# A change to a kernel

A Trainium2 kernel in raw Bass. Each change is traced through the code before it is run; then its result is given, and at the end why.

## The inputs

From the reference program:

~~~python
D_MODEL = 1024
BATCH = 1
SEQ = 256
DEPTH = 2
N_A = DEPTH // 2
N_B = DEPTH - N_A
H_A = 4
DK_A = D_MODEL // H_A
DV_A = 2 * DK_A
WIDTH_A = H_A * DV_A
CHUNK = 128
ROPE_BASE_A = 10000.0
H_B = 16
QK_NOPE = 128
QK_ROPE = 64
V_HEAD = 128
Q_LORA = 768
KV_LORA = 512
WIDTH_B = H_B * V_HEAD
Q_BLOCK = 128
ROPE_BASE_B = 10000.0
IN_A = H_A * DK_A * 2 + WIDTH_A + WIDTH_A
IN_B = Q_LORA + WIDTH_B
DEEPNORM_ALPHA = (2.0 * DEPTH) ** 0.25
DEEPNORM_BETA = (8.0 * DEPTH) ** -0.25
DEPTH_2 = 1
CHUNK_2 = 64
D_RNN = 1024
RNN_BLOCKS = 16
RNN_BLOCK_DIM = D_RNN // RNN_BLOCKS
CONV_WIDTH = 4
LRU_C = 8.0
N_HEADS = 16
N_KV_HEADS = 4
HEAD_DIM = 64
D_ATTN = N_HEADS * HEAD_DIM
D_KV = N_KV_HEADS * HEAD_DIM
IDX_HEADS = 8
IDX_DIM = 64
TOPK_MAX = 256
D_FF = 4 * D_MODEL
N_BRANCHES = 2
EPS = 1e-6
SPLITS = (D_RNN, D_RNN, D_ATTN, D_KV, D_KV, IDX_HEADS * IDX_DIM, IDX_DIM, IDX_HEADS, N_BRANCHES * D_MODEL)
_drawn_inputs = setup_inputs
def setup_inputs(seed=0):
    out = dict(first_inputs(seed))
    for name, value in second_inputs(seed + 1).items():
        if name != "x":
            out[name + "_2"] = value
    return out
def setup_inputs(seed=0):
    import zlib
    import numpy as np
    out = dict(_drawn_inputs(seed))
    spreads = {}
    factors = {'b_q_norm': 8.0,
     'kv_norm': 8.0,
     'norm1_w_2': 3.254,
     'rg_ba_2': 8.0,
     'rg_bx_2': 8.0,
     'q_norm_w_2': 8.0,
     'k_norm_w_2': 8.0,
     'idx_k_norm_w_2': 4.378,
     'gate_b_2': 8.0,
     'norm2_w_2': 3.208}
    for name, (base, spread) in spreads.items():
        noise = np.random.default_rng([zlib.crc32(name.encode()), seed]).standard_normal(out[name].shape)
        drawn = base * np.exp(spread * noise) if base else spread * noise
        out[name] = __import__('jax').numpy.asarray(drawn.astype(out[name].dtype))
    for name, factor in factors.items():
        out[name] = (out[name] * factor).astype(out[name].dtype)
    return out
~~~

## The kernel

This version passes the check below. Parts that the changes do not touch are left out, as marked.

~~~python
import numpy as np
import concourse.bass as bass
from concourse import mybir
F32 = mybir.dt.float32
F32R = mybir.dt.float32r
ACT = mybir.ActivationFunctionType
ALU = mybir.AluOpType
AX = mybir.AxisListType
P = 128
D = 1024
S = 256
NT = S // P
KD = D // P
HA, DKA, DVA = 4, 256, 512
WA = HA * DVA
HB, NOPE, ROPE, VH = 16, 128, 64, 128
QL, KVL = 768, 512
SCALE_B = float(NOPE + ROPE) ** -0.5
ALPHA = 4.0 ** 0.25
DOWN = KVL + 2 * ROPE
QC, KC = NOPE + ROPE, NOPE + VH
DR, HC, HKV, DC = 1024, 16, 4, 64
IH, ID = 8, 64
TOPK = 64
CH = 64
DFF = 4096
SCALE_C = float(DC) ** -0.5
IDX_SCALE = (float(ID) ** -0.5) * (float(IH) ** -0.5)
NH = HC + HKV + 1
COLUMNS = ("b_q_norm", "kv_norm", "norm1_w_2", "rg_ba_2", "rg_bx_2", "rg_lambda_2", "conv_b_2", "gate_b_2", "norm2_w_2")
COLUMNS_C = (("norm1_w_2", 8), ("norm2_w_2", 8), ("rg_ba_2", 8), ("rg_bx_2", 8), ("rg_lambda_2", 8), ("conv_b_2", 8),
             ("conv_w_2", 32), ("gate_b_2", 16), ("head_norms", 3))
RING = 4
SLOT = 2048
WARM = (20, 36)
AHEAD = 3
U_RET, U_AOUT, U_QLAT, U_DOWN, U_PAIR, U_BOUT = 0, 24, 32, 36, 40, 72
U_QKVI, U_RNNX, U_MAIN, U_OATTN, U_WOUT, U_FFIN, U_FFOUT, U_END = 80, 88, 92, 108, 112, 116, 132, 148
LO_ON_POOL = (92, 94)
TURN = {"x": 0, "a": 4, "qlat": 8, "lat": 11, "h": 13, "ya": 17, "res": 21}
ROOT = {"ret": 0, "ln0": 4, "qlat": 6, "lat": 7, "ln1": 8, "rms": 10, "heads": 11}
SEMAPHORES = (
    *(f"w_landed{r}" for r in range(RING)), "w_hi", "w_lo", "w_lo_pool", "w_used",
    "x_in0", "x_in1", "ident_in", "ropeA_in", "decay_in", "lnw0_in", "lnw1_in", "tablesB_in", "columns_in", "kw_in",
    "rgw_in", "out0", "out1",
    "v_own", "a_own", "g_own",
    "turned", "turned_hi", "turned_lo", "rs_var", "rs_std",
    "a_raw", "a_sin", "a_rope", "a_scored", "a_sm", "a_v0", "a_v1", "a_inner", "a_o", "a_gate", "a_gated0", "a_gated1",
    "a_oturned", "a_oT_hi", "a_oT_lo",
    "o_prod", "ln_shift", "ln_scaled", "ln_t0", "ln_t1",
    "b_squared", "b_qlat", "b_lat", "b_xr", "b_rotated", "b_kr", "b_gate", "b_scored", "b_pmax", "b_masked", "b_pexp", "b_p",
    "b_pturned", "b_pT", "b_valued", "b_og", "b_oT_hi", "b_oT_lo", "b_qn", "b_cos", "b_sin", "b_qr", "b_kn", "b_v",
    "c_sq", "c_total", "c_h0", "c_h1", "c_drain_a", "c_drain_v", "c_kw_hi", "c_kw_lo", "c_sp_in", "c_sp_exp", "c_zeros",
    "c_ikw_mm", "c_ikw", "c_heads_v", "c_heads_g", "c_conv0", "c_conv", "small_mm", "small_read", "ix_acc", "selected",
    "rec_ix", "rec_exp", "rec_root", "rec_sum", "rec_u", "rec_scan", "rec_y", "rec_yhi", "rec_ylo", "gelu", "g_tanh",
# ... lines 56 to 59 left out
    def __init__(self, engine, sem):
        self.engine, self.sem, self.n = engine, sem, 0
    def mark(self, instruction):
        instruction.then_inc(self.sem, 1)
        self.n += 1
    def wait(self):
        self.engine.wait_ge(self.sem, self.n)
def lo_count(u):
    return u + 1 - sum(n <= u for n in LO_ON_POOL)
def wait_lo(k, engine, u):
    if u in LO_ON_POOL:
        engine.wait_ge(k.s["w_lo_pool"], LO_ON_POOL.index(u) + 1)
    else:
        engine.wait_ge(k.s["w_lo"], lo_count(u))
class Kernel:
    def __init__(self, nc, d, out):
        self.nc, self.d, self.out = nc, d, out
        self.T, self.V, self.A, self.G, self.SP = nc.tensor, nc.vector, nc.scalar, nc.gpsimd, nc.sync
        self.s = {name: nc.alloc_semaphore(name) for name in SEMAPHORES}
        self.v_own = Order(self.V, self.s["v_own"])
        self.a_own = Order(self.A, self.s["a_own"])
        self.g_own = Order(self.G, self.s["g_own"])
        self.ps = nc.alloc_psum_tensor("ps", [P, 8, 512], F32)
        self.top = (nc.sbuf_base + 31) // 32 * 32
        self.at = {}
        place_shared(self)
        place_retention(self)
        place_latent(self)
        place_hybrid(self)
    def place(self, name, shape, dtype=F32, at=None):
        at = self.top if at is None else at
        size = int(np.prod(shape[1:])) * 4
        t = self.nc.alloc_sbuf_tensor_at(name, shape, dtype, offset=at)
        self.top = at + (size + 31) // 32 * 32
        if self.top > self.nc.sbuf_usable_end:
            raise ValueError(f"{name} ends {self.top - self.nc.sbuf_usable_end} bytes after the SBUF")
        self.at[name] = at
        return t
def place_shared(k):
    k.raw = [k.place(f"w_raw{r}", [P, SLOT]) for r in range(RING)]
    k.hi = k.place("w_hi_ring", [P, RING, SLOT], F32R)
    k.lo = k.place("w_lo_ring", [P, RING, SLOT], F32R)
    k.res = k.place("res", [P, NT, D])
    k.xT = [k.place("xT_hi", [P, KD, S], F32R), k.place("xT_lo", [P, KD, S], F32R)]
    k.st = k.place("st", [P, NT, 2, 6])
    k.mv = k.place("mv", [P, NT, 2])
    norms = k.place("norms", [P, 4, NT])
    k.rs, k.shift = norms[:, 0, :], norms[:, 3, :]
    k.tmp = [norms[:, 1 + n, :] for n in range(2)]
    k.ident = k.place("ident", [P, P])
    k.phase = k.top
def place_retention(k):
    k.a_oT = [k.place("a_oT_hi", [P, WA // P, S], F32R, at=k.phase), k.place("a_oT_lo", [P, WA // P, S], F32R)]
    k.a_raw = k.place("a_qk_raw", [P, 4, S])
    k.a_tcos = k.place("a_tcos", [P, 4, S])
    k.a_tsin = k.place("a_tsin", [P, 4, S])
    k.a_qk = k.place("a_qk", [P, 4, S])
    k.a_sm = k.place("a_scores", [P, 3 * P])
    k.a_v = k.place("a_v", [P, NT, DVA])
    k.a_g = k.place("a_gate", [P, NT, DVA])
    k.a_o = k.place("a_o", [P, NT, DVA])
    k.a_st = k.place("a_stats", [P, NT, 6])
    k.a_mv = k.place("a_mv", [P, NT, 2])
    k.a_rs = k.place("a_rs", [P, NT])
    k.a_tmp = [k.place(f"a_tmp{n}", [P, NT])[:, :] for n in range(2)]
    k.a_rope = k.place("ropeA", [P, 2, S])
    k.a_decay = k.place("decay", [P, HA, 3 * P])
    k.lnw = [k.place("lnw0", [P, 2, D])]
def place_latent(k):
    k.b_oT = [k.place("b_oT_hi", [P, HB, S], F32R, at=k.phase), k.place("b_oT_lo", [P, HB, S], F32R)]
    k.b_rope, k.b_rot, k.b_mask = (k.place(n, s) for n, s in (("ropeB", [P, 2, S]), ("rotB", [P, P]), ("maskB", [P, 3 * P])))
    k.b_qnorm, k.b_kvnorm = k.place("qnorm", [P, QL // P]), k.place("kvnorm", [P, KVL // P])
    end = k.top
    k.b_lat = k.place("b_lat", [P, NT, KVL], at=k.phase)
    k.b_qlat = k.place("b_qlat", [P, NT, QL])
    k.b_junk = k.place("b_junk", [P, 4, 512])
    k.top = end
    k.b_qlatT = [k.place("b_qlatT_hi", [P, QL // P, S], F32R), k.place("b_qlatT_lo", [P, QL // P, S], F32R)]
    k.b_latT = [k.place("b_latT_hi", [P, KVL // P, S], F32R), k.place("b_latT_lo", [P, KVL // P, S], F32R)]
    k.b_kr = k.place("b_kr", [P, 2, S])
    k.b_qn, k.b_kn = k.place("b_qn", [P, 2, 2, S]), k.place("b_kn", [P, 2, 2, S])
    k.b_v, k.b_gate = k.place("b_v", [P, 2, NT, 2 * VH]), k.place("b_gate", [P, 2, 2, S])
    k.b_qr, k.b_p, k.b_pT = (k.place(n, [P, 2, c]) for n, c in (("b_qr", S), ("b_p", 3 * P), ("b_pT", 3 * P)))
    k.b_xr, k.b_xc, k.b_xs = (k.place(n, [P, S]) for n in ("b_xr", "b_xc", "b_xs"))
    k.b_og = k.place("b_og", [P, 2, S])
    few = k.place("b_few", [P, 5, 2, 2])
    k.b_sq, k.b_sq2, k.b_nmax, k.b_sums, k.b_rsum = (few[:, n, :, :] for n in range(5))
    k.lnw.append(k.place("lnw1", [P, 2, D], at=k.at["ropeB"]))
def place_hybrid(k):
    k.top = k.phase
    k.c_qk = k.place("c_qk", [P, NT, D + 256])
    k.c_v = k.place("c_v", [P, NT, 256])
    k.c_iq = k.place("c_iq", [P, NT, IH * ID])
    k.c_qT = k.place("c_qT", [P, KD, S])
    k.c_kz = k.place("c_kz", [P, HKV, S])
    k.c_iqT = k.place("c_iqT", [P, IH // 2, S])
    k.c_ikz = k.place("c_ikz", [P, 2, S])
    k.c_isc = k.place("c_isc", [P, NT, S])
    k.c_xc = k.place("c_xc", [P, KD, S])
    k.c_ig = k.place("c_ig", [P, KD, S])
    k.c_aa = k.place("c_aa", [P, KD, S])
    k.c_gel = k.place("c_gel", [P, KD, S])
    k.c_rgw = k.place("c_rgw", [P, 2, KD, P])
    k.c_g0 = k.place("c_g0", [P, KD, S])
    k.c_ikw = k.place("c_ikw", [P, NT, 2 * ID + IH])
    columns = k.place("c_columns", [P, sum(n for _, n in COLUMNS_C)])
    k.c_columns, k.vec, at = columns, {}, 0
    for name, n in COLUMNS_C:
        k.vec[name], at = columns[:, at:at + n], at + n
    lam = k.place("c_lam", [P, 6, 8])
    k.c_hlam8, k.c_nlam8, k.c_lam = lam[:, 0, :], lam[:, 1, :], [lam[:, 3 + n, :] for n in range(3)]
    k.c_hs, k.c_hr, *k.c_ht = (k.place(n, [P, NT, NH]) for n in ("c_hs", "c_hr", "c_ht0", "c_ht1"))
    few = k.place("c_few", [P, 54])
    k.c_squares = few[:, 0:4].rearrange("p (b t) -> p b t", b=2)
    k.c_m8 = few[:, 4:20].rearrange("p (t n) -> p t n", t=NT)
    k.c_cnt = few[:, 20:22]
    k.c_smx, k.c_ssum = (few[:, n:n + 8].rearrange("p (q r) -> p q r", q=2) for n in (22, 30))
    k.c_inverse = few[:, 38:54].rearrange("p (g q r) -> p g q r", g=2, q=2)
    k.c_rr = k.place("c_rr", [P, KD, S], at=k.at["c_qk"])
    k.c_ya = k.place("c_ya", [P, NT, D], at=k.at["c_qk"])
    k.c_rl = k.place("c_rl", [P, 2, 3 * P], at=k.at["c_iq"])
    k.c_wk = k.place("c_wk", [P, NT, S], at=k.at["c_iq"])
    k.c_eqs = k.place("c_eqs", [P, NT, S])
    k.c_ones = k.place("c_ones", [P, S], at=k.at["c_iqT"])
    k.c_cum = k.place("c_cum", [P, NT, S])
    k.c_pT = k.place("c_pT", [P, 4, 3 * P], at=k.at["c_iqT"])
    k.c_h = k.place("c_h", [P, NT, D], at=k.at["c_xc"])
    k.c_kw_raw = k.place("c_kw_raw", [P, KD, 2 * ID + IH], at=k.at["c_ig"])
    k.c_kw = [k.place(f"c_kw_{n}", [P, KD, 2 * ID + IH], F32R) for n in ("hi", "lo")]
    k.c_junk = k.place("c_junk", [P, NT, D], at=k.at["c_gel"])
    k.c_yT = [k.place("c_yT_hi", [P, KD, S], F32R, at=k.at["c_xc"]), k.place("c_yT_lo", [P, KD, S], F32R)]
    k.c_p = k.place("c_p", [P, 4, 3 * P], at=k.at["c_aa"])
    k.c_g1 = k.place("c_g1", [P, KD, S], at=k.at["c_rgw"])
    k.c_fT = [k.place("c_fT_hi", [P, DFF // P, S], F32R, at=k.phase), k.place("c_fT_lo", [P, DFF // P, S], F32R)]
    k.c_fr = k.place("c_fr", [P, 4, 2, S])
    k.c_junk2 = k.place("c_junk2", [P, NT, D], at=k.phase)
def load(k, u, src):
    if u >= RING:
        wait_lo(k, k.SP, u - RING)
    k.SP.dma_start(k.raw[u % RING][:, 0:src.shape[-1]], src).then_inc(k.s[f"w_landed{u % RING}"], 16)
def sp_program(k):
    d, s = k.d, k.s
    for b in range(2):
        cols = slice(b * 512, (b + 1) * 512)
        k.SP.dma_start(k.res[:, :, cols], d["x"][0][:, cols].rearrange("(t p) n -> p t n", p=P)).then_inc(s[f"x_in{b}"], 16)
    for h in range(HA):
        for n in range(6):
            load(k, U_RET + 6 * h + n, d["a_w_in"][h, n])
    sp_output(k, U_AOUT, d["a_w_out"])
    for n in range(4):
        load(k, U_QLAT + n, d["b_w_qlat"][n // 2, n % 2])
    for n in range(4):
        load(k, U_DOWN + n, d["kv_w_down"][0, n])
    for pair in range(HB // 2):
        u = U_PAIR + 4 * pair
        load(k, u, d["b_w_gate"][pair])
# ... lines 216 to 239 left out
def sp_output(k, u, w):
    for n in range(6):
        load(k, u + n, w[n // 3, n % 3])
    for b in range(2):
        load(k, u + 6 + b, w[b, 3])
def mm3(k, out, lhs, rhs, start, stop):
    (lh, ll), (rh, rl) = lhs, rhs
    k.T.matmul(out, lh, rh, start=start, stop=False, skip_group_check=True)
    k.T.matmul(out, lh, rl, start=False, stop=False, skip_group_check=True)
    return k.T.matmul(out, ll, rh, start=False, stop=stop, skip_group_check=True)
def weights(k, u, nk, cols):
    wait_lo(k, k.T, u)
    return [z[:, u % RING, 0:nk * cols].rearrange("p (k n) -> p k n", k=nk) for z in (k.hi, k.lo)]
def token_major(k, u, xT, k0, nk, cols, outs, first, last, ready=None):
    wh, wl = weights(k, u, nk, cols)
    for n in range(nk):
        if ready is not None and n % 2 == 0:
            k.T.wait_ge(k.s["turned_lo"], ready + (k0 + n) // 2 + 1)
        for t in range(NT):
            x = tuple(z[:, k0 + n, t * P:(t + 1) * P] for z in xT)
            m = mm3(k, outs[t], x, (wh[:, n, :], wl[:, n, :]), first and n == 0, last and n == nk - 1)
    m.then_inc(k.s["w_used"], 1)
def feature_major(k, u, xT, nk, cols, outs, ready=None):
    wh, wl = weights(k, u, nk, cols)
    for part in (range(0, nk // 2), range(nk // 2, nk)):
        for c, out in enumerate(outs):
            for n in part:
                if ready is not None and c == 0 and n % 2 == 0:
                    k.T.wait_ge(k.s["turned_lo"], ready + n // 2 + 1)
                w = tuple(z[:, n, c * P:(c + 1) * P] for z in (wh, wl))
                m = mm3(k, out, w, tuple(z[:, n, :] for z in xT), n == 0 and c % 2 == 0, n == nk - 1)
    m.then_inc(k.s["w_used"], 1)
def halves(*banks):
    return [b[:, n * S:(n + 1) * S] for b in banks for n in range(2)]
def keep_warm(k, products):
    for _ in range(products):
        k.T.matmul(k.ps[:, 7, :], k.xT[0][:, 0, 0:P], k.xT[0][:, 0:2, :].rearrange("p k s -> p (k s)"),
                   start=True, stop=True, skip_group_check=True)
def pe_turn_pair(k, name, pair, src, bank):
    for n in range(2):
        for t in range(NT):
            m = k.T.transpose(bank[:, (2 * n + t) * P:(2 * n + t + 1) * P], src(t, 2 * pair + n), k.ident[:, :])
    m.then_inc(k.s["turned"], 1)
def pe_program(k):
    T, s, ps = k.T, k.s, k.ps
    T.wait_ge(s["ident_in"], 16)
    for n in range(4):
        T.wait_ge(s[f"x_in{n // 2}"], 16)
        pe_turn_pair(k, "x", n, lambda t, c: k.res[:, t, c * P:(c + 1) * P], ps[:, 4 + n, :])
    for h in range(HA):
        pe_retention(k, h)
    pe_output(k, 0, U_AOUT, k.a_oT, pe_retention_hooks(k))
    keep_warm(k, WARM[0])
    for n in range(4):
        T.wait_ge(s["ln_t0"], n // 2 + 1)
        T.wait_ge(s["ln_t1"], n // 2 + 1)
# ... lines 296 to 303 left out
def pe_retention(k, h):
    T, s, ps = k.T, k.s, k.ps
# ... lines 306 to 323 left out
    for e, cols in enumerate((slice(0, 2 * P), slice(2 * P, 3 * P))):
# ... lines 325 to 330 left out
    if h:
        T.wait_ge(s["a_oT_lo"], 2 * h)
    token_major(k, u + 4, k.xT, 0, 4, 512, g_out, True, False)
    T.wait_ge(s["a_sm"], h + 1)
# ... lines 335 to 337 left out
    T.matmul(ps[:, 7, :], k.a_sm[:, P:2 * P], k.a_v[:, 0, :], start=True, stop=False)
    T.matmul(ps[:, 7, :], k.a_sm[:, 2 * P:3 * P], k.a_v[:, 1, :], start=False, stop=True).then_inc(s["a_inner"], 1)
    token_major(k, u + 5, k.xT, 4, 4, 512, g_out, False, True)
def pe_turn_head(k, h, banks):
    for n in range(2):
        b = k.ps[:, banks[n], :]
        for c in range(2):
            for t in range(NT):
                m = k.T.transpose(b[:, (2 * c + t) * P:(2 * c + t + 1) * P], k.a_o[:, t, (2 * n + c) * P:(2 * n + c + 1) * P],
                                  k.ident[:, :])
        m.then_inc(k.s["a_oturned"], 1)
def pe_retention_hooks(k):
    T, s = k.T, k.s
    def first():
        T.wait_ge(s["a_oT_lo"], 2 * (HA - 1))
        T.wait_ge(s["a_raw"], 2 * HA)
        T.wait_ge(s["a_sm"], HA)
    def gates_read():
        T.wait_ge(s["a_gate"], HA)
    def last_head():
        T.wait_ge(s["a_gated0"], HA)
        T.wait_ge(s["a_gated1"], HA)
        pe_turn_head(k, HA - 1, (4, 5))
    def last_split():
        T.wait_ge(s["a_oT_lo"], 2 * HA)
    return {0: [first], 3: [gates_read], 5: [last_head], 6: [last_split]}
def pe_output(k, layer, u, oT, hooks):
# ... lines 365 to 372 left out
    for t in range(NT):
        for b in range(2):
            for n in range(4):
                x = tuple(z[:, 12 + n, t * P:(t + 1) * P] for z in oT)
                m = mm3(k, k.ps[:, 2 * b + t, :], x, tuple(z[:, n, :] for z in w[b]), False, n == 3)
            m.then_inc(k.s["o_prod"] if t == 0 else k.s["w_used"], 1)
def pe_latents(k):
    T, s, ps = k.T, k.s, k.ps
# ... lines 381 to 399 left out
    T, s, ps, par = k.T, k.s, k.ps, pair % 2
# ... lines 401 to 409 left out
    for q, cols in enumerate((slice(0, P), slice(P, 3 * P))):
# ... lines 411 to 414 left out
def pe_turn_p(k, pair, h):
    T, s, i = k.T, k.s, 2 * pair + h
    T.wait_ge(s["b_p"], i + 1)
    if i:
        T.wait_ge(s["b_pT"], i)
    for n in range(3):
        m = T.transpose(k.ps[:, 6, n * P:(n + 1) * P], k.b_p[:, h, n * P:(n + 1) * P], k.ident[:, :])
    m.then_inc(s["b_pturned"], 1)
def pe_values(k, pair, h):
    T, s, par, i = k.T, k.s, pair % 2, 2 * pair + h
    T.wait_ge(s["b_pT"], i + 1)
    if pair:
        T.wait_ge(s["b_og"], pair)
    out, cols = k.ps[:, 7, h * S:(h + 1) * S], slice(h * VH, (h + 1) * VH)
    T.matmul(out, k.b_v[:, par, 0, cols], k.b_pT[:, h, 0:2 * P], start=h == 0, stop=False, skip_group_check=True)
    T.matmul(out[:, P:2 * P], k.b_v[:, par, 1, cols], k.b_pT[:, h, 2 * P:3 * P], start=False, stop=True,
             skip_group_check=True).then_inc(s["b_valued"], 1)
def pe_pair(k, pair):
    T, s, ps = k.T, k.s, k.ps
# ... lines 434 to 437 left out
    if pair == 0:
        T.wait_ge(s["b_xr"], 1)
        T.matmul(ps[:, 7, 0:S], k.b_rot[:, :], k.b_xr[:, :], start=True, stop=True).then_inc(s["b_rotated"], 1)
        T.wait_ge(s["b_lat"], 1)
        for n in range(2):
# ... lines 443 to 474 left out
    T.wait_ge(s["b_xr"], pair + 2)
    T.matmul(ps[:, 2, S:2 * S], k.b_rot[:, :], k.b_xr[:, :], start=True, stop=True).then_inc(s["b_rotated"], 1)
    if pair:
        pe_turn_p(k, pair - 1, 1)
        pe_values(k, pair - 1, 0)
        pe_values(k, pair - 1, 1)
def pe_attention_hooks(k):
    T, s, last = k.T, k.s, HB // 2 - 1
    def banks_read():
        T.wait_ge(s["b_gate"], last + 1)
        T.wait_ge(s["b_qn"], last + 1)
    def outputs_split():
        T.wait_ge(s["b_oT_lo"], last)
    def keys_read():
        T.wait_ge(s["b_sin"], last + 1)
        T.wait_ge(s["b_kn"], last + 1)
    def last_split():
        T.wait_ge(s["b_oT_lo"], last + 1)
    return {0: [banks_read],
            1: [lambda: pe_scores(k, last, 0)],
# ... lines 495 to 498 left out
QCOLS = (slice(0, P), slice(P, 3 * P))
def pe_small_bank(k, i):
    if i >= 4:
        k.T.wait_ge(k.s["small_read"], i - 3)
    return k.ps[:, 4 + i % 4, :]
def pe_to_features(k, i, name, t0):
    bank = pe_small_bank(k, i)
    for n in range(1 if name == "ik" else 2):
        for t in range(NT):
            tile = {"q": t0 + n, "k": D // P + n, "iq": t0 + n, "ik": 0}[name]
            src = {"q": k.c_qk, "k": k.c_qk, "iq": k.c_iq, "ik": k.c_ikw}[name][:, t, tile * P:(tile + 1) * P]
            m = k.T.transpose(bank[:, (2 * n + t) * P:(2 * n + t + 1) * P], src, k.ident[:, :])
    m.then_inc(k.s["small_mm"], 1)
def pe_index_scores(k, i, hd):
    bank = pe_small_bank(k, i)
    for q, cols in enumerate(QCOLS):
        m = k.T.matmul(bank[:, cols], k.c_iqT[:, hd // 2, q * P:(q + 1) * P], k.c_ikz[:, hd % 2, 0:(q + 1) * P],
                       start=q == 0, stop=True, skip_group_check=True)
    m.then_inc(k.s["small_mm"], 1)
def pe_recurrence_gates(k, i, n):
    bank = pe_small_bank(k, i)
    k.T.matmul(bank[:, 0:S], k.c_rgw[:, 0, n, :], k.c_xc[:, n, :], start=True, stop=True, skip_group_check=True)
    k.T.matmul(bank[:, S:2 * S], k.c_rgw[:, 1, n, :], k.c_xc[:, n, :], start=False, stop=True,
               skip_group_check=True).then_inc(k.s["small_mm"], 1)
def pe_attention_scores(k, g):
    T, s, ps = k.T, k.s, k.ps
# ... lines 525 to 536 left out
    T, s, ps = k.T, k.s, k.ps
# ... lines 538 to 549 left out
def pe_attention_values(k, g):
    T, s, ps = k.T, k.s, k.ps
    T.wait_ge(s["pt_in"], 4 * (g + 1))
    if g:
        T.wait_ge(s["c_out"], g)
    for q in range(NT):
        for r in range(4):
            o = ps[:, 7, (4 * q + r) * DC:(4 * q + r + 1) * DC]
            for n in range(q + 1):
                m = T.matmul(o, k.c_pT[:, r, (q + n) * P:(q + n + 1) * P], k.c_v[:, n, g * DC:(g + 1) * DC],
                             start=q == 0 and r == 0, stop=n == q, skip_group_check=True)
    m.then_inc(s["val_mm"], 1)
def pe_hybrid(k):
    T, s, ps = k.T, k.s, k.ps
# ... lines 564 to 636 left out
    T, s, ps = k.T, k.s, k.ps
# ... lines 638 to 648 left out
def act_hi(k, u):
    if u >= U_END:
        return
    k.A.wait_ge(k.s[f"w_landed{u % RING}"], 16 * (u // RING + 1))
    if u >= RING:
        k.A.wait_ge(k.s["w_used"], u - RING + 1)
    k.A.activation(k.hi[:, u % RING, :], k.raw[u % RING][:, :], ACT.Copy).then_inc(k.s["w_hi"], 1)
def act_turned(k, name, pair, bank, hi, weight=None):
    k.A.wait_ge(k.s["turned"], TURN[name] + pair + 1)
    if weight is None:
        k.A.activation(hi[:, 2 * pair:2 * pair + 2, :], bank.rearrange("p (k s) -> p k s", k=2), ACT.Copy).then_inc(
            k.s["turned_hi"], 1)
        return
    for n in range(2):
        tile = 2 * pair + n
        m = k.A.activation(hi[:, tile, :], bank[:, n * S:(n + 1) * S], ACT.Copy, scale=weight[:, tile:tile + 1])
    m.then_inc(k.s["turned_hi"], 1)
def act_root(k, i, tmp):
    k.A.wait_ge(k.s["rs_var"], i + 1)
    k.A.activation(tmp[1], tmp[0], ACT.Sqrt).then_inc(k.s["rs_std"], 1)
def act_dma(k, sem, dst, src):
    k.A.dma_start(dst, src).then_inc(k.s[sem], 16)
def act_program(k):
    A, s, d, ps = k.A, k.s, k.d, k.ps
# ... lines 673 to 687 left out
    act_hi(k, U_AOUT + 6 + AHEAD)
    A.wait_ge(s["a_oT_lo"], 2 * HA)
    A.wait_ge(s["a_o"], HA)
    for name, dst in (("k_ropeB", k.b_rope), ("k_rotB", k.b_rot), ("k_maskB", k.b_mask), ("b_q_norm", k.b_qnorm), ("kv_norm", k.b_kvnorm)):
# ... lines 692 to 704 left out
    A, s, ps = k.A, k.s, k.ps
# ... lines 706 to 726 left out
def act_turned_head(k, h, banks):
    for n in range(2):
        k.A.wait_ge(k.s["a_oturned"], 2 * h + n + 1)
        k.A.activation(k.a_oT[0][:, 4 * h + 2 * n:4 * h + 2 * n + 2, :], k.ps[:, banks[n], :].rearrange("p (k s) -> p k s", k=2),
                       ACT.Copy).then_inc(k.s["a_oT_hi"], 1)
def act_layer_norm(k, layer):
    A, s = k.A, k.s
    act_root(k, ROOT[f"ln{layer}"], [z[:, 0:1] for z in k.tmp])
    A.wait_ge(s["ln_shift"], layer + 1)
    for b in range(2):
        r = k.res[:, 0, b * 512:(b + 1) * 512]
        A.activation(r, r, ACT.Identity, bias=k.shift[:, 0:1], scale=k.rs[:, 0:1]).then_inc(s["ln_scaled"], 1)
    act_root(k, ROOT[f"ln{layer}"] + 1, [z[:, 1:2] for z in k.tmp])
def act_latents(k):
    A, s, ps = k.A, k.s, k.ps
# ... lines 742 to 761 left out
def act_exps(k, pair, h):
    A, s, i = k.A, k.s, 2 * pair + h
    A.wait_ge(s["b_pmax"], i + 1)
    for q, cols in enumerate((slice(0, P), slice(P, 3 * P))):
        m = A.activation(k.b_p[:, h, cols], k.b_p[:, h, cols], ACT.Exp, bias=k.b_nmax[:, h, q:q + 1], accum_out=k.b_rsum[:, h, q:q + 1])
    m.then_inc(s["b_pexp"], 1)
def act_pT(k, pair, h):
    A, s, i = k.A, k.s, 2 * pair + h
    A.wait_ge(s["b_pturned"], i + 1)
    if pair:
        A.wait_ge(s["b_valued"], i - 1)
    A.activation(k.b_pT[:, h, :], k.ps[:, 6, 0:3 * P], ACT.Copy).then_inc(s["b_pT"], 1)
def act_oT(k, pair):
    k.A.wait_ge(k.s["b_og"], pair + 1)
    k.A.activation(k.b_oT[0][:, 2 * pair:2 * pair + 2, :], k.b_og[:, :, :], ACT.Copy).then_inc(k.s["b_oT_hi"], 1)
def act_pair(k, pair):
    A, s, ps, par = k.A, k.s, k.ps, pair % 2
# ... lines 779 to 802 left out
def act_attention_output(k):
# ... lines 804 to 814 left out
    act_hi(k, U_BOUT + 5 + AHEAD)
    A.wait_ge(s["b_oT_lo"], last + 1)
    for n, name in enumerate(("ln_g", "ln_b")):
        act_dma(k, "lnw1_in", k.lnw[1][:, n, :], d[name][1:2, :].broadcast_to([P, D]))
# ... lines 819 to 822 left out
def act_hybrid(k):
    A, s, ps, vec = k.A, k.s, k.ps, k.vec
    A.wait_ge(s["columns_in"], 16)
    for t, b in ((0, 0), (1, 0), (1, 1), (0, 1)):
        cols = slice(b * 512, (b + 1) * 512)
        A.wait_ge(s["ln_t1" if t else "ln_t0"], 2 + b + 1)
        m = A.activation(k.c_junk[:, t, cols], k.res[:, t, cols], ACT.Square, accum_out=k.c_squares[:, b, t:t + 1])
    m.then_inc(s["c_sq"], 1)
    act_root(k, ROOT["rms"], k.tmp)
    A.wait_ge(s["c_total"], 1)
    for b in range(2):
        cols = slice(b * 512, (b + 1) * 512)
        A.activation(k.c_h[:, 1, cols], k.res[:, 1, cols], ACT.Copy, scale=k.rs[:, 1:2]).then_inc(s["c_h1"], 1)
    for n in range(4):
        act_turned(k, "h", n, ps[:, 4 + n, :], k.xT[0], vec["norm1_w_2"])
# ... lines 838 to 881 left out
    for n in range(16):
# ... lines 883 to 904 left out
        elif n == 9:
            A.wait_ge(s["rec_y"], 1)
            A.activation(k.c_yT[0][:, :, :], k.c_gel[:, :, :], ACT.Copy).then_inc(s["rec_yhi"], 1)
        if n >= 8 and n % 2 == 0:
            act_attention_pT(k, (n - 8) // 2)
# ... lines 910 to 925 left out
    for n in range(4):
        act_hi(k, U_OATTN + n + AHEAD)
        A.wait_ge(s["mix_sum"], n + 1)
        A.activation(k.xT[0][:, 2 * n:2 * n + 2, :], k.c_g0[:, 2 * n:2 * n + 2, :], ACT.Copy, scale=0.5).then_inc(s["mix_hi"], 1)
    for n in range(4):
        act_hi(k, U_WOUT + n + AHEAD)
# ... lines 932 to 948 left out
def act_index_scores(k, i, hd):
    A, s = k.A, k.s
    A.wait_ge(s["small_mm"], i + 1)
    if hd >= 2:
        A.wait_ge(s["ix_acc"], hd - 1)
    A.activation(k.c_rl[:, hd % 2, :], k.ps[:, 4 + i % 4, 0:3 * P], ACT.Relu).then_inc(s["small_read"], 1)
def act_recurrence_gates(k, i, n):
    A, s, bank = k.A, k.s, k.ps[:, 4 + i % 4, :]
    A.wait_ge(s["small_mm"], i + 1)
    A.activation(k.c_rr[:, n, :], bank[:, 0:S], ACT.Sigmoid, bias=k.vec["rg_ba_2"][:, n:n + 1])
    A.activation(k.c_ig[:, n, :], bank[:, S:2 * S], ACT.Sigmoid, bias=k.vec["rg_bx_2"][:, n:n + 1]).then_inc(s["small_read"], 1)
def act_attention_exps(k, g):
    A, s = k.A, k.s
    A.wait_ge(s["sc_max"], g + 1)
    if g:
        A.wait_ge(s["sc_inv"], g)
    for r in range(4):
        for q, cols in enumerate(QCOLS):
            m = A.activation(k.c_p[:, r, cols], k.c_p[:, r, cols], ACT.Exp, bias=k.c_smx[:, q, r:r + 1], accum_out=k.c_ssum[:, q, r:r + 1])
    m.then_inc(s["sc_exp"], 1)
def act_attention_pT(k, g):
    A, s = k.A, k.s
    for r in range(4):
        A.wait_ge(s["pt_mm"], 4 * g + r + 1)
        if g and r == 0:
            A.wait_ge(s["val_mm"], g)
        A.activation(k.c_pT[:, r, :], k.ps[:, (2, 3, 7, 2)[r], 0:3 * P], ACT.Copy).then_inc(s["pt_in"], 1)
def act_feed_forward(k):
    A, s, ps = k.A, k.s, k.ps
# ... lines 978 to 982 left out
    for n in range(16):
# ... lines 984 to 988 left out
        A.wait_ge(s["ff_sq"], n + 1)
        A.activation(k.c_fT[0][:, 2 * n:2 * n + 2, :], k.c_fr[:, n % 4, :, :], ACT.Copy).then_inc(s["ff_hi"], 1)
    for n in range(16):
        act_hi(k, U_FFOUT + n + AHEAD)
def dve_lo(k, u):
    if u >= U_END or u in LO_ON_POOL:
        return
    k.V.wait_ge(k.s["w_hi"], u + 1)
    k.V.tensor_tensor(k.lo[:, u % RING, :], k.raw[u % RING][:, :], k.hi[:, u % RING, :].bitcast(F32), ALU.subtract).then_inc(
        k.s["w_lo"], 1)
def dve_turned(k, name, pair, bank, xT, weight=None):
    k.V.wait_ge(k.s["turned_hi"], TURN[name] + pair + 1)
    hi, lo = xT
    if weight is None:
        tiles = slice(2 * pair, 2 * pair + 2)
# ... lines 1004 to 1010 left out
    m.then_inc(k.s["turned_lo"], 1)
def dve_root(k, i, var, out, eps, tmp, scale=1.0, meanwhile=None):
    V, own = k.V, k.v_own
    V.tensor_scalar(tmp[0], var, scale, eps, ALU.mult, ALU.add).then_inc(k.s["rs_var"], 1)
    if meanwhile:
        meanwhile()
# ... lines 1017 to 1028 left out
    V, s, ps = k.V, k.s, k.ps
# ... lines 1030 to 1054 left out
    V, s, ps, own = k.V, k.s, k.ps, k.v_own
# ... lines 1056 to 1090 left out
def dve_turned_head(k, h, banks):
    for n in range(2):
        tiles = slice(4 * h + 2 * n, 4 * h + 2 * n + 2)
        k.V.wait_ge(k.s["a_oT_hi"], 2 * h + n + 1)
        k.V.tensor_tensor(k.a_oT[1][:, tiles, :], k.ps[:, banks[n], :].rearrange("p (k s) -> p k s", k=2),
                          k.a_oT[0][:, tiles, :].bitcast(F32), ALU.subtract).then_inc(k.s["a_oT_lo"], 1)
def dve_layer_norm(k, layer, u):
    V, s, own, lnw = k.V, k.s, k.v_own, k.lnw[layer]
    def add(t, b):
        r = k.res[:, t, b * 512:(b + 1) * 512]
        if t == 0:
            V.wait_ge(s["o_prod"], 2 * layer + b + 1)
        else:
            V.wait_ge(s["w_used"], u + 7 + b)
        own.mark(V.scalar_tensor_tensor(r, r, ALPHA, k.ps[:, 2 * b + t, :], ALU.mult, ALU.add))
        own.wait()
        own.mark(V.bn_stats(k.st[:, t, b, :], r))
    def root(t, meanwhile):
        own.wait()
        own.mark(V.bn_aggr(k.mv[:, t, :], k.st[:, t, :, :].rearrange("p a b -> p (a b)")))
        own.wait()
        dve_root(k, ROOT[f"ln{layer}"] + t, k.mv[:, t, 1:2], k.rs[:, t:t + 1], 1e-5, [z[:, t:t + 1] for z in k.tmp],
                 meanwhile=meanwhile)
    def centre():
        V.wait_ge(s[f"lnw{layer}_in"], 32)
        for b in range(2):
            cols = slice(b * 512, (b + 1) * 512)
            r = k.res[:, 1, cols]
            own.mark(V.scalar_tensor_tensor(r, r, k.mv[:, 1, 0:1], lnw[:, 0, cols], ALU.subtract, ALU.mult))
# ... lines 1120 to 1126 left out
        cols = slice(b * 512, (b + 1) * 512)
# ... lines 1128 to 1130 left out
    V, s, ps, own = k.V, k.s, k.ps, k.v_own
# ... lines 1132 to 1153 left out
def dve_key_rotary(k):
    V, s, ps, own = k.V, k.s, k.ps, k.v_own
    V.wait_ge(s["b_xr"], 1)
    own.mark(V.tensor_tensor(k.b_xc[:, :], k.b_xr[:, :], k.b_rope[:, 0, :], ALU.mult))
    V.wait_ge(s["b_rotated"], 1)
    own.mark(V.tensor_tensor(k.b_xs[:, :], ps[:, 7, 0:S], k.b_rope[:, 1, :], ALU.mult))
    own.wait()
    for n in range(2):
        rows = slice(n * ROPE, (n + 1) * ROPE)
        m = V.tensor_tensor(k.b_kr[rows, n, :], k.b_xc[rows, :], k.b_xs[rows, :], ALU.add)
    m.then_inc(s["b_kr"], 1)
def dve_softmax(k, pair, h):
    V, s, ps, own, i = k.V, k.s, k.ps, k.v_own, 2 * pair + h
    qcols = (slice(0, P), slice(P, 3 * P))
    V.wait_ge(s["b_scored"], i + 1)
    if pair:
        V.wait_ge(s["b_pturned"], i - 1)
    V.memset(k.b_nmax[:, h, :], 0.0)
    for q, cols in enumerate(qcols):
        m = V.tensor_tensor_reduce(out=k.b_p[:, h, cols], in0=ps[:, 5, cols], in1=k.b_mask[:, cols], scale=SCALE_B, scalar=-3.0e38,
                                   op0=ALU.add, op1=ALU.max, accum_out=k.b_sums[:, h, q:q + 1])
    m.then_inc(s["b_masked"], 1)
    V.wait_ge(s["b_masked"], i + 1)
    V.tensor_scalar(k.b_nmax[:, h, :], k.b_sums[:, h, :], -1.0, None, ALU.mult).then_inc(s["b_pmax"], 1)
    V.wait_ge(s["b_pexp"], i + 1)
    own.mark(V.reciprocal(k.b_rsum[:, h, :], k.b_rsum[:, h, :]))
    own.wait()
    for q, cols in enumerate(qcols):
        m = V.tensor_scalar(k.b_p[:, h, cols], k.b_p[:, h, cols], k.b_rsum[:, h, q:q + 1], None, ALU.mult)
    m.then_inc(s["b_p"], 1)
def dve_og(k, pair):
    V, s = k.V, k.s
    V.wait_ge(s["b_valued"], 2 * pair + 2)
    if pair:
        V.wait_ge(s["b_oT_lo"], pair)
    V.tensor_tensor(k.b_og[:, :, :], k.ps[:, 7, :].rearrange("p (h s) -> p h s", h=2), k.b_gate[:, pair % 2, :, :],
                    ALU.mult).then_inc(s["b_og"], 1)
def dve_pair(k, pair):
    V, s, ps, par = k.V, k.s, k.ps, pair % 2
# ... lines 1193 to 1212 left out
    if pair:
        V.wait_ge(s["b_qr"], pair)
    V.tensor_tensor(k.b_xs[:, :], ps[:, 2, S:2 * S], k.b_rope[:, 1, :], ALU.mult).then_inc(s["b_sin"], 1)
    V.wait_ge(s["w_used"], u + 4)
    V.tensor_copy(k.b_v[:, par, :, :], ps[:, 4, :].rearrange("p (t n) -> p t n", t=2)).then_inc(s["b_v"], 1)
def dve_attention_output(k):
    last = HB // 2 - 1
    dve_lo(k, U_BOUT + AHEAD)
    dve_lo(k, U_BOUT + 1 + AHEAD)
    dve_softmax(k, last, 0)
    dve_lo(k, U_BOUT + 2 + AHEAD)
    dve_softmax(k, last, 1)
    dve_lo(k, U_BOUT + 3 + AHEAD)
    dve_lo(k, U_BOUT + 4 + AHEAD)
    dve_og(k, last)
    dve_lo(k, U_BOUT + 5 + AHEAD)
    dve_lo(k, U_BOUT + 6 + AHEAD)
def dve_softplus8(k):
    V, own, s = k.V, k.v_own, k.s
    lam, (t, e, q) = k.vec["rg_lambda_2"], k.c_lam
    def then(instruction):
        own.mark(instruction)
        own.wait()
# ... lines 1236 to 1250 left out
def dve_hybrid(k):
    V, s, ps, own, vec = k.V, k.s, k.ps, k.v_own, k.vec
# ... lines 1253 to 1259 left out
        cols = slice(b * 512, (b + 1) * 512)
# ... lines 1261 to 1301 left out
    for n in range(16):
# ... lines 1303 to 1313 left out
        elif n == 3:
            dve_selection_bias(k)
            V.wait_ge(s["rec_ix"], 1)
            V.wait_ge(s["rec_exp"], 1)
            V.scalar_tensor_tensor(k.c_ig[:, :, :], k.c_aa[:, :, :], 1.0, k.c_ig[:, :, :], ALU.add, ALU.mult).then_inc(s["rec_sum"], 1)
        elif n in (4, 5):
            if n == 4:
                V.wait_ge(s["rec_u"], 1)
            for c in range(4 * (n - 4), 4 * (n - 4) + 4):
                V.tensor_tensor_scan(k.c_rr[:, c, :], k.c_aa[:, c, :], k.c_ig[:, c, :], 0.0, ALU.mult, ALU.add).then_inc(s["rec_scan"], 1)
        if n >= 8 and n % 2 == 0:
            g = (n - 8) // 2
# ... lines 1326 to 1361 left out
    V, own, cw = k.V, k.v_own, k.vec["conv_w_2"]
# ... lines 1363 to 1374 left out
def dve_index_scores(k, hd):
    V, s = k.V, k.s
    V.wait_ge(s["small_read"], 4 + hd + 1)
    if hd:
        V.wait_ge(s["ix_acc"], hd)
    for q, cols in enumerate(QCOLS):
        o, w = k.c_isc[:, q, 0:(q + 1) * P], k.c_ikw[:, q, 2 * ID + hd:2 * ID + hd + 1]
        if hd == 0:
            m = V.tensor_scalar(o, k.c_rl[:, 0, cols], w, None, ALU.mult)
        else:
            m = V.scalar_tensor_tensor(o, k.c_rl[:, hd % 2, cols], w, o, ALU.mult, ALU.add)
    m.then_inc(s["ix_acc"], 1)
WIDTHS = [(q, (q + 1) * P) for q in range(NT)]
def dve_select(k, first, last):
    V, own, isc, wk, m8 = k.V, k.v_own, k.c_isc, k.c_wk, k.c_m8
# ... lines 1390 to 1406 left out
def dve_selected_ties(k):
    V, own, isc, wk, m8, eqs, cum, cnt = k.V, k.v_own, k.c_isc, k.c_wk, k.c_m8, k.c_eqs, k.c_cum, k.c_cnt
    own.wait()
    for q, n in WIDTHS:
        V.tensor_scalar(eqs[:, q, 0:n], isc[:, q, 0:n], m8[:, q, 7:8], None, ALU.is_equal)
        own.mark(V.tensor_scalar(wk[:, q, 0:n], isc[:, q, 0:n], m8[:, q, 7:8], None, ALU.is_gt, ALU.add, accum_out=cnt[:, q:q + 1]))
    own.wait()
    own.mark(V.tensor_scalar(cnt[:, :], cnt[:, :], -1.0, float(TOPK), ALU.mult, ALU.add))
    for q, n in WIDTHS:
        own.mark(V.tensor_tensor_scan(cum[:, q, 0:n], k.c_ones[:, 0:n], eqs[:, q, 0:n], 0.0, ALU.mult, ALU.add))
def dve_selection_bias(k):
    V, own, wk, eqs, cum, cnt = k.V, k.v_own, k.c_wk, k.c_eqs, k.c_cum, k.c_cnt
    own.wait()
    for q, n in WIDTHS:
        own.mark(V.scalar_tensor_tensor(eqs[:, q, 0:n], cum[:, q, 0:n], cnt[:, q:q + 1], eqs[:, q, 0:n], ALU.is_le, ALU.mult))
    own.wait()
    for q, n in WIDTHS:
        own.mark(V.tensor_tensor(wk[:, q, 0:n], wk[:, q, 0:n], eqs[:, q, 0:n], ALU.add))
    own.wait()
    for q, n in WIDTHS:
        m = V.tensor_scalar(k.c_isc[:, q, 0:n], wk[:, q, 0:n], 1.0e30, -1.0e30, ALU.mult, ALU.add)
    m.then_inc(k.s["selected"], 1)
def dve_attention_scores(k, g):
    V, s, ps, own, isc = k.V, k.s, k.ps, k.v_own, k.c_isc
# ... lines 1431 to 1448 left out
def dve_attention_values(k, g):
    V, s = k.V, k.s
    V.wait_ge(s["val_mm"], g + 1)
    V.wait_ge(s["sc_inv"], g + 1)
    if g == 0:
        V.wait_ge(s["rec_y"], 1)
    for q in range(NT):
        m = V.tensor_tensor(k.c_ya[:, q, g * 4 * DC:(g + 1) * 4 * DC].rearrange("p (r n) -> p r n", r=4),
                            k.ps[:, 7, 4 * q * DC:4 * (q + 1) * DC].rearrange("p (r n) -> p r n", r=4),
                            k.c_inverse[:, g % 2, q, :].unsqueeze(2).broadcast_to([P, 4, DC]), ALU.mult)
    m.then_inc(s["c_out"], 1)
def dve_feed_forward(k):
    V, s, ps, own = k.V, k.s, k.ps, k.v_own
# ... lines 1462 to 1480 left out
def pool_lo(k, u):
    k.G.wait_ge(k.s["w_hi"], u + 1)
    k.G.tensor_tensor(k.lo[:, u % RING, :], k.raw[u % RING][:, :], k.hi[:, u % RING, :].bitcast(F32), ALU.subtract).then_inc(
        k.s["w_lo_pool"], 1)
def pool_layer_norm(k, layer):
    G, s, own, lnw = k.G, k.s, k.g_own, k.lnw[layer]
    G.wait_ge(s[f"lnw{layer}_in"], 32)
    for b in range(2):
        cols = slice(b * 512, (b + 1) * 512)
        r = k.res[:, 0, cols]
        G.wait_ge(s["ln_scaled"], 2 * layer + b + 1)
        own.mark(G.tensor_tensor(r, r, lnw[:, 0, cols], ALU.mult))
        own.wait()
        G.tensor_tensor(r, r, lnw[:, 1, cols], ALU.add).then_inc(s["ln_t0"], 1)
def pool_oT(k, pair):
    tiles = slice(2 * pair, 2 * pair + 2)
    k.G.wait_ge(k.s["b_oT_hi"], pair + 1)
    k.G.tensor_tensor(k.b_oT[1][:, tiles, :], k.b_og[:, :, :], k.b_oT[0][:, tiles, :].bitcast(F32), ALU.subtract).then_inc(
        k.s["b_oT_lo"], 1)
def pool_program(k):
# ... lines 1501 to 1513 left out
    for pair in range(HB // 2):
# ... lines 1515 to 1519 left out
        else:
            G.wait_ge(s["b_kr"], 1)
        G.tensor_tensor(k.b_xc[:, :], k.b_xr[:, :], k.b_rope[:, 0, :], ALU.mult).then_inc(s["b_cos"], 1)
        G.wait_ge(s["b_cos"], pair + 1)
        G.wait_ge(s["b_sin"], pair + 1)
# ... lines 1525 to 1528 left out
def pool_hybrid(k):
# ... lines 1530 to 1540 left out
    G.wait_ge(s["c_conv"], 4)
    G.tensor_tensor(k.c_ig[:, :, :], k.c_ig[:, :, :], k.c_xc[:, :, :], ALU.mult).then_inc(s["rec_ix"], 1)
    G.wait_ge(s["rec_root"], 1)
    G.wait_ge(s["rec_sum"], 1)
# ... lines 1545 to 1548 left out
    G.wait_ge(s["rec_yhi"], 1)
    G.tensor_tensor(k.c_yT[1][:, :, :], k.c_gel[:, :, :], k.c_yT[0][:, :, :].bitcast(F32), ALU.subtract).then_inc(s["rec_ylo"], 1)
    for n in range(16):
        G.wait_ge(s["ff_hi"], n + 1)
# ... lines 1553 to 1558 left out
def build(nc, d, out):
    k = Kernel(nc, d, out)
    sp_program(k)
    pe_program(k)
    act_program(k)
    dve_program(k)
    pool_program(k)
def units(w, k, n):
    K, N = w.shape
    w = w.reshape(K // (P * k), k, P, N // n, n).transpose(3, 0, 2, 1, 4)
    return np.ascontiguousarray(w).reshape(N // n, K // (P * k), P, k * n)
def layout(inputs):
# ... lines 1571 to 1574 left out
    at = np.cumsum([HA * DKA, HA * DKA, WA])
# ... lines 1576 to 1605 left out
    norms = [np.tile(out.pop(n)[0], 2) for n in ("q_norm_w_2", "k_norm_w_2", "idx_k_norm_w_2")]
# ... lines 1607 to 1616 left out
def rope_angles(dim):
    f = np.float32
    inv = (f(10000.0) ** (-np.arange(dim // 2, dtype=f) / f(dim // 2))).astype(f)
    return np.arange(S, dtype=f)[None, :] * inv[:, None]
def constants():
    f = np.float32
    ang = rope_angles(DKA)
    out = {"k_ident": np.eye(P, dtype=f), "k_ropeA": np.stack([np.cos(ang), np.sin(ang)], 1).astype(f)}
    lg = np.log1p(-np.exp2(-5.0 - np.arange(HA)))
    e, n = np.arange(P)[:, None], np.arange(S)[None, :]
    m = np.where(n >= e, np.exp(np.maximum(n - e, 0)[None] * lg[:, None, None]), 0.0) / np.sqrt(DKA)
    m = np.concatenate([m, m[:, :, 0:P]], 2)
    out["k_decay"] = np.ascontiguousarray(m.transpose(1, 0, 2)).astype(f)
    ang = np.tile(rope_angles(ROPE), (2 * P // ROPE, 1))
    out["k_ropeB"] = np.stack([np.cos(ang), np.sin(ang)], 1).astype(f)
    rot = np.zeros((P, P), f)
    for r in range(P):
        half = ROPE // 2
        if r % ROPE < half:
            rot[r + half, r] = -1.0
        else:
            rot[r - half, r] = 1.0
    out["k_rotB"] = rot
    causal = np.where(np.arange(P)[None, :] <= np.arange(P)[:, None], 0.0, -1.0e30).astype(f)
    out["k_maskB"] = np.concatenate([causal, np.zeros((P, P), f), causal], 1)
    return out
def kernel(**inputs):
    import concourse.bacc as bacc
    from concourse.bass_utils import run_bass_kernel_spmd
    arrays = {**layout(inputs), **constants()}
    nc = bacc.Bacc("TRN2", target_bir_lowering=False, num_devices=1)
    d = {n: nc.dram_tensor("in_" + n, a.shape, mybir.dt.from_np(a.dtype), kind="ExternalInput").ap()
         for n, a in arrays.items()}
    out = nc.dram_tensor("out", (1, S, D), F32, kind="ExternalOutput").ap()
    build(nc, d, out)
    r = run_bass_kernel_spmd(nc, [{"in_" + n: a for n, a in arrays.items()}], core_ids=[0])
    return r.results[0]["out"]
~~~

## The check

Each version is built for the chip and then run in the instruction-level simulator with its race detector on. The run must end, and the outputs must be finite and agree with the reference within bounds. A version can fail by a data race, a semaphore race, a deadlock, NaN or inf, wrong values, a read of memory that it has not written, or a refusal by the build. The simulator fills memory that was never written with NaN and refuses most reads of bytes that still belong to an earlier tile.

## Change 1, to the kernel above

~~~diff
--- before.py
+++ after.py
@@ -34,6 +34,7 @@
 SLOT = 2048
 WARM = (20, 36)
 AHEAD = 3
+PAD = 4
 U_RET, U_AOUT, U_QLAT, U_DOWN, U_PAIR, U_BOUT = 0, 24, 32, 36, 40, 72
 U_QKVI, U_RNNX, U_MAIN, U_OATTN, U_WOUT, U_FFIN, U_FFOUT, U_END = 80, 88, 92, 108, 112, 116, 132, 148
 LO_ON_POOL = (92, 94)
@@ -80,14 +81,18 @@
         self.a_own = Order(self.A, self.s["a_own"])
         self.g_own = Order(self.G, self.s["g_own"])
         self.ps = nc.alloc_psum_tensor("ps", [P, 8, 512], F32)
-        self.top = (nc.sbuf_base + 31) // 32 * 32
+        self.top = (nc.sbuf_base + 63) // 64 * 64
         self.at = {}
         place_shared(self)
         place_retention(self)
         place_latent(self)
         place_hybrid(self)
+    def place_tiles(self, name, tiles, at=None):
+        return [self.place(f"{name}_{part}", [P, tiles, S + PAD], F32R, at=at if part == "hi" else None)[:, :, 0:S] for part in ("hi", "lo")]
     def place(self, name, shape, dtype=F32, at=None):
         at = self.top if at is None else at
+        if dtype == F32R:
+            at = (at + 63) // 64 * 64
         size = int(np.prod(shape[1:])) * 4
         t = self.nc.alloc_sbuf_tensor_at(name, shape, dtype, offset=at)
         self.top = at + (size + 31) // 32 * 32
@@ -97,10 +102,10 @@
         return t
 def place_shared(k):
     k.raw = [k.place(f"w_raw{r}", [P, SLOT]) for r in range(RING)]
-    k.hi = k.place("w_hi_ring", [P, RING, SLOT], F32R)
-    k.lo = k.place("w_lo_ring", [P, RING, SLOT], F32R)
+    k.hi = k.place("w_hi_ring", [P, RING, SLOT + PAD], F32R)[:, :, 0:SLOT]
+    k.lo = k.place("w_lo_ring", [P, RING, SLOT + PAD], F32R)[:, :, 0:SLOT]
     k.res = k.place("res", [P, NT, D])
-    k.xT = [k.place("xT_hi", [P, KD, S], F32R), k.place("xT_lo", [P, KD, S], F32R)]
+    k.xT = k.place_tiles("xT", KD)
     k.st = k.place("st", [P, NT, 2, 6])
     k.mv = k.place("mv", [P, NT, 2])
     norms = k.place("norms", [P, 4, NT])
@@ -109,7 +114,7 @@
     k.ident = k.place("ident", [P, P])
     k.phase = k.top
 def place_retention(k):
-    k.a_oT = [k.place("a_oT_hi", [P, WA // P, S], F32R, at=k.phase), k.place("a_oT_lo", [P, WA // P, S], F32R)]
+    k.a_oT = k.place_tiles("a_oT", WA // P, k.phase)
     k.a_raw = k.place("a_qk_raw", [P, 4, S])
     k.a_tcos = k.place("a_tcos", [P, 4, S])
     k.a_tsin = k.place("a_tsin", [P, 4, S])
@@ -126,16 +131,16 @@
     k.a_decay = k.place("decay", [P, HA, 3 * P])
     k.lnw = [k.place("lnw0", [P, 2, D])]
 def place_latent(k):
-    k.b_oT = [k.place("b_oT_hi", [P, HB, S], F32R, at=k.phase), k.place("b_oT_lo", [P, HB, S], F32R)]
-    k.b_rope, k.b_rot, k.b_mask = (k.place(n, s) for n, s in (("ropeB", [P, 2, S]), ("rotB", [P, P]), ("maskB", [P, 3 * P])))
+    k.b_oT = [k.place(f"b_oT_{part}", [P, HB, S], F32R, at=k.phase if part == "hi" else None) for part in ("hi", "lo")]
+    k.b_rope, k.b_rot, k.b_mask = (k.place(n, s) for n, s in (("ropeB", [P, 2, S]), ("rotB", [P, P]), ("maskB", [P, 2 * P])))
     k.b_qnorm, k.b_kvnorm = k.place("qnorm", [P, QL // P]), k.place("kvnorm", [P, KVL // P])
     end = k.top
     k.b_lat = k.place("b_lat", [P, NT, KVL], at=k.phase)
     k.b_qlat = k.place("b_qlat", [P, NT, QL])
     k.b_junk = k.place("b_junk", [P, 4, 512])
     k.top = end
-    k.b_qlatT = [k.place("b_qlatT_hi", [P, QL // P, S], F32R), k.place("b_qlatT_lo", [P, QL // P, S], F32R)]
-    k.b_latT = [k.place("b_latT_hi", [P, KVL // P, S], F32R), k.place("b_latT_lo", [P, KVL // P, S], F32R)]
+    k.b_qlatT = [k.place(f"b_qlatT_{part}", [P, QL // P, S], F32R) for part in ("hi", "lo")]
+    k.b_latT = [k.place(f"b_latT_{part}", [P, KVL // P, S], F32R) for part in ("hi", "lo")]
     k.b_kr = k.place("b_kr", [P, 2, S])
     k.b_qn, k.b_kn = k.place("b_qn", [P, 2, 2, S]), k.place("b_kn", [P, 2, 2, S])
     k.b_v, k.b_gate = k.place("b_v", [P, 2, NT, 2 * VH]), k.place("b_gate", [P, 2, 2, S])
@@ -187,10 +192,10 @@
     k.c_kw_raw = k.place("c_kw_raw", [P, KD, 2 * ID + IH], at=k.at["c_ig"])
     k.c_kw = [k.place(f"c_kw_{n}", [P, KD, 2 * ID + IH], F32R) for n in ("hi", "lo")]
     k.c_junk = k.place("c_junk", [P, NT, D], at=k.at["c_gel"])
-    k.c_yT = [k.place("c_yT_hi", [P, KD, S], F32R, at=k.at["c_xc"]), k.place("c_yT_lo", [P, KD, S], F32R)]
-    k.c_p = k.place("c_p", [P, 4, 3 * P], at=k.at["c_aa"])
+    k.c_yT = k.place_tiles("c_yT", KD, k.at["c_xc"])
+    k.c_p = k.place("c_p", [P, 4, 3 * P], at=k.at["c_aa"] + 1024)
     k.c_g1 = k.place("c_g1", [P, KD, S], at=k.at["c_rgw"])
-    k.c_fT = [k.place("c_fT_hi", [P, DFF // P, S], F32R, at=k.phase), k.place("c_fT_lo", [P, DFF // P, S], F32R)]
+    k.c_fT = k.place_tiles("c_fT", DFF // P, k.phase)
     k.c_fr = k.place("c_fr", [P, 4, 2, S])
     k.c_junk2 = k.place("c_junk2", [P, NT, D], at=k.phase)
 def load(k, u, src):
@@ -273,8 +278,8 @@
     return [b[:, n * S:(n + 1) * S] for b in banks for n in range(2)]
 def keep_warm(k, products):
     for _ in range(products):
-        k.T.matmul(k.ps[:, 7, :], k.xT[0][:, 0, 0:P], k.xT[0][:, 0:2, :].rearrange("p k s -> p (k s)"),
-                   start=True, stop=True, skip_group_check=True)
+        k.T.matmul(k.ps[:, 7, :].rearrange("p (k s) -> p k s", k=2), k.xT[0][:, 0, 0:P], k.xT[0][:, 0:2, :], start=True, stop=True,
+                   skip_group_check=True)
 def pe_turn_pair(k, name, pair, src, bank):
     for n in range(2):
         for t in range(NT):
@@ -1170,7 +1175,7 @@
         V.wait_ge(s["b_pturned"], i - 1)
     V.memset(k.b_nmax[:, h, :], 0.0)
     for q, cols in enumerate(qcols):
-        m = V.tensor_tensor_reduce(out=k.b_p[:, h, cols], in0=ps[:, 5, cols], in1=k.b_mask[:, cols], scale=SCALE_B, scalar=-3.0e38,
+        m = V.tensor_tensor_reduce(out=k.b_p[:, h, cols], in0=ps[:, 5, cols], in1=k.b_mask[:, P - q * P:2 * P], scale=SCALE_B, scalar=-3.0e38,
                                    op0=ALU.add, op1=ALU.max, accum_out=k.b_sums[:, h, q:q + 1])
     m.then_inc(s["b_masked"], 1)
     V.wait_ge(s["b_masked"], i + 1)
@@ -1638,7 +1643,7 @@
             rot[r - half, r] = 1.0
     out["k_rotB"] = rot
     causal = np.where(np.arange(P)[None, :] <= np.arange(P)[:, None], 0.0, -1.0e30).astype(f)
-    out["k_maskB"] = np.concatenate([causal, np.zeros((P, P), f), causal], 1)
+    out["k_maskB"] = np.concatenate([np.zeros((P, P), f), causal], 1)
     return out
 def kernel(**inputs):
     import concourse.bacc as bacc
~~~

### Trace

1. Hunks in order.
- `PAD = 4` is a new constant. `top` is rounded to 64 bytes, and F32R placements are aligned to 64.
- `place_tiles` allocates `[P, tiles, S + PAD]` and returns the view `[:, :, 0:S]`.
- `w_hi_ring` and `w_lo_ring` get a row pitch of 2052, and `xT` is padded.
- `a_oT` is padded.
- `b_oT`, `b_qlatT` and `b_latT` are rewritten without padding. `maskB` shrinks from 3P to 2P columns.
- `c_yT` is padded, `c_p` moves to `c_aa + 1024`, and `c_fT` is padded.
- `keep_warm` uses 3-D operands on bank 7.
- The softmax mask slice becomes `P - q * P:2 * P`, and the `k_maskB` constant loses its first block.

2. Mask. For q=0 the slice is 128:256, which is the causal block, and `cols` is 0:128. For q=1 the slice is 0:256, zeros then causal, and `cols` is 128:384. The old columns 0:128 were causal and 128:384 were zeros then causal, so the values are identical. The tensor `[P, 2*P]` matches the constant `[zeros, causal]`. Correct.

3. `keep_warm`. The rhs `k.xT[0][:, 0:2, :]` has partition, 2 (step 260) and 256 (step 1) elements, 512 columns in all. The output is bank 7 viewed as 2 by 256, one 2 KiB bank. Partitions come from dim 0 alone. The padding is never touched, because every view stops at S, so unwritten NaN in the pad is not read. The same holds for the rings: `act_hi` writes `[:, r, :]` of the 2048-wide view, and `weights` reads `0:nk*cols` of it.

4. Shared addresses, relative to the aligned base.
- The raws end at 32768. Each ring takes 4·2052·4 = 32832, giving 65600 and 98432. `res` ends at 106624.
- Each `xT` part takes 8·260·4 = 8320, giving 114944 and 123264. `st` ends at 123360, `mv` at 123392, `norms` at 123424, `ident` at 123936.
- Thus `phase` = 123936, which is 32 mod 64, so an F32R tensor placed at phase starts at 123968. The old phase was 123552.

5. Does latent still fit? Each `b_oT` part takes 16384: 123968 to 140352, then to 156736. `ropeB` ends at 158784, `rotB` at 159296, `maskB` at 160320, the two norms at 160384. `b_qlatT` ends at 172672, `b_latT` at 180864, `b_kr` at 182912, qn and kn at 191104, v and gate at 199296. `b_qr` ends at 201344, p and pT at 207488, xr/xc/xs at 210560, `b_og` at 212608, `b_few` at 212704. The old end was 212800. The new end is 96 bytes lower, and base rounding adds at most 32, so it fits wherever the old one did. Retention ends at 204032 (step 6) and hybrid's `c_few` at 212640, both lower.

6. Retention. Each `a_oT` part takes 16·260·4 = 16640: hi from 123968 to 140608, lo from 140608 to 157248. Then the three pieces up to `a_tsin` end at 169536, `a_qk` at 173632, and so on to `lnw0` at 204032.

7. Do retention and latent still agree at their border? In the old layout both `a_oT_lo` and `b_oT_lo` ended at 123552 + 32768 = 156320, and `ropeB` began exactly there, on `a_qk_raw`. Now `a_oT_lo` ends at 157248 while `ropeB` begins at 156736. Tile 15 of `a_oT_lo` starts at 140608 + 15·1040 = 156208, and its data ends at 157232. So `ropeB` bytes 0 to 496 lie on tile 15, elements 132 to 255, all inside the second token half (128 to 255).

8. Who writes `ropeB`, and when? In `act_program`: `act_hi(k, U_AOUT + 6 + AHEAD)`, then `A.wait_ge(s["a_oT_lo"], 2 * HA)`, `A.wait_ge(s["a_o"], HA)`, then the loop whose first pair is `("k_ropeB", k.b_rope)`. The loop's body is left out; its header pairs a source name with a destination. The two waits say that DVE has written the split of the last head (a_oT_lo = 8) and that `a_o` is done. Neither says that PE has read it.

9. Who reads tile 15 last? `pe_output` ends with `for t`, `for b`, `for n in range(4)`, `x = z[:, 12 + n, t * P:(t + 1) * P]`. At t=1, n=3 it reads tile 15, elements 128 to 255, of both parts, `ll` being the lo operand of the third product in `mm3`. That happens for b=0 and b=1, after the hook `last_split` has waited `a_oT_lo` ≥ 8. So the same increment releases both PE's reads and the DMA.

10. Could `act_hi` supply the order? Its u is 24 + 6 + 3 = 33, and it waits `w_used` ≥ 33 − 4 + 1 = 30. Units 0 to 29 are consumed, which leaves 30 and 31, whose products are the final loop. Their `w_used` increments come at t=1 for b=0 and b=1, bringing the count to 31 and 32. A count of 30 is reached before those reads. `a_o` comes from the last head and precedes the transposes. No printed wait reaches 32. In the old layout none was needed, because the destinations covered only `a_qk_raw` (156320 to 160416) and 64 bytes past it into `a_tcos`.

11. How near in time? After the last split PE has t=0 and t=1 with b=0,1, four by three products each, before finishing; the DMA is issued at once on ACT's queue. The Trainium skill's DMA page says completion is tracked by semaphore and that ordering comes from waits alone, so the write and the read are unordered whichever lands first.

12. Hybrid overlays, briefly. `c_xc` is 160800, `c_ig` 168992, `c_aa` 177184, `c_gel` 185376. `c_yT_hi` spans 160832 to 169152 and `c_yT_lo` 169152 to 177472, which is 288 bytes into `c_aa`. `c_p` at 178208 to 184352 clears both neighbours. `yT` is written after `rec_y`; the pool lines between scan and `rec_y` are left out, so the scan's order is not judged.

13. `c_fT` spans 123968 to 157248 and 157248 to 190528, and `c_fr` ends at 198720, below `c_g0` at 201760. `c_kw` runs 173376 to 182080, inside `c_ig` and `c_aa`. `lnw1` at 156736 to 164928 ends inside `b_qlatT_hi`, as before, and its load waits `b_oT_lo` ≥ 8, by which time pair work has ended. `ropeB` stays the lone exposed overlap found.

14. Weighing. The mask, padding and space sums hold. The padded `a_oT` pushes its lo part 512 bytes past the unpadded `b_oT` that still fixes `ropeB`. The rope load is gated on the split's write, not on PE's last read of tile 15. The race is expected on every schedule by ordering alone; corrupted values could follow, but the detector meets the conflict first. The remaining doubt is the hidden loop body, which could hold a further wait.

Verdict before the run: it fails with a data race (chance of passing: 5 in 100).

### Result

The version failed with a data race.

~~~text
RaceCondition: Single-core race (core 0)
READ(a_oT_lo_63) without proper synchronization with prior op WRITE(ropeB_82) that updates tablesB_in to 16, but this READ only waited on tablesB_in >= 0. The prior op is SDMA packets on HWDGE queue of Activation (qActDynamicHW) engines 0,1,2,3,4,5,6,7,8,9,10,11,12,13,14,15 (#5 on engine 0).
Prior Instruction I-6866 : ACT DMACopy wait:S[a_o]>=4 out=[dt.float32@ropeB_82_set:[[512, 128], [1, 512]]] in=[dt.float32@in_k_ropeB_set:[[512, 128], [1, 512]]] queue=qActDynamicHW mode=Copy oob_is_err=True cce_op=AluOpType.bypass single_packet=False ant_dge_precooked=True  update:S[tablesB_in]+=16
Current Instruction I-1559 :  PE Matmult out=[dt.float32@ps_set+512:[[4096, 128], [1, 512]]] in=[dt.float32r@w_hi_ring_53_set+5640:[[8208, 128], [1, 512]], dt.float32r@a_oT_lo_63_set+4028:[[4160, 128], [1, 128]]] start_tensor_calc=False stop_tensor_calc=True tile_size=(128, 128) tile_position=(0, 0)  update:S[w_used]++1
~~~

## Trying a fix

Steps 7 to 10 found this fault. The message's write to `ropeB_82`, issued by ACT after `a_o` reached 4, meets PE's read at `a_oT_lo_63_set+4028`: tile 15, element 128, since 15·260 + 128 = 4028. A repair must order that DMA after `w_used` reaches 32.

~~~diff
--- before.py
+++ after.py
@@ -694,4 +694,5 @@
     A.wait_ge(s["a_oT_lo"], 2 * HA)
     A.wait_ge(s["a_o"], HA)
+    A.wait_ge(s["w_used"], U_AOUT + 8)
     for name, dst in (("k_ropeB", k.b_rope), ("k_rotB", k.b_rot), ("k_maskB", k.b_mask), ("b_q_norm", k.b_qnorm), ("kv_norm", k.b_kvnorm)):
         act_dma(k, "tablesB_in", dst[tuple(slice(None) for _ in dst.shape)], d[name])
~~~

`U_AOUT + 8` is 32, the count that PE's last product at t=1, b=1 gives, so every read of tile 15 precedes the load. No address moves. The new risk is a deadlock: `act_hi` has already converted units up to 33, and the last head's split is complete, so PE likely needs nothing further from ACT. The hidden DVE order and the hybrid overlays, whose padded ends moved, leave some doubt about a second race. Chance of passing: 87 in 100.

The patched version passed the check.

The run confirms that the wait cures the reported race and does not deadlock; the patched version was not run on a chip. That PE "likely needs nothing further from ACT" was a guess at left-out lines. "A repair must order that DMA" is too strong: separate bytes would also do. The padding stays. The overlap of the other four table loads with PE's last products, which share no bytes, is given up.

## Why change 1 failed

Where two tensors share bytes, each write of the later one to those bytes must be ordered after the last read of them through the earlier one. The message reports such a write and read with no order between them. Before the change equal ends made the bytes disjoint.

A chip is likely harmed too, not run: the DMA page has the issuing sequencer wait before dispatch, and those waits do not cover PE's read, so the table could replace split values before the matmul loads them.

The trace in hindsight. The forecast before the run of change 1 was right. Steps 7 to 10 decided it: the border at 156736 against 157248, and waits that stop at the split's write. One sentence of step 10 is false as worded: "No printed wait reaches 32". `dve_layer_norm` waits `w_used` at `u + 7 + b`, which is 32 for unit base 24 and b=1, and later `act_hi` calls wait for more. What holds is that no printed wait on ACT before the rope load reaches 32, and the conclusion stands. Step 8 rested on a left-out loop body and step 10 on unseen lines for where `a_o` is incremented. The result settles the doubt about a hidden wait: none ordered this pair. The patched version, with the same addresses, hybrid overlays and softmax mask, passes, so the check objects to nothing in what steps 2 and 12 judged.

To carry over. When padding enlarges one phase's tile, recompute where it ends against the next phase's unpadded overlay, and where they share bytes, check that the writes there are ordered after the last read of those bytes, not merely after their earlier write, or place the two apart.
